# A change to a kernel

A Trainium2 kernel in raw Bass. Each change is traced through the code before it is run; then its result is given, and at the end why.

## The inputs

From the reference program:

~~~python
D_MODEL = 1024
BATCH = 1
SEQ = 256
DEPTH = 2
DEC_BATCH = 8
DEC_SEQ = 8
PAST_LEN = 1024
PAGE_SIZE = 128
H_A = 4
DK_A = 64
DV_A = 128
RET_CHUNK = 128
H_B = 4
DH_B = 64
DIL_PATTERNS = ((128, 1), (512, 4), (2048, 16))
WIN_MAX = 2048
H_C = 4
DQK_C = 32
DV_C = 64
H_X = 4
DH_X = D_MODEL // H_X
N_MEM = 256
D_FF = 2816
N_BUCKETS = 32
MAX_DISTANCE = 128
BLOCK = 128
ROPE_BASE = 10000.0
LN_EPS = 1e-5
RMS_EPS = 1e-6
NEG_INF = -1e30
DEEPNORM_ALPHA = (2 * DEPTH) ** 0.25
DEEPNORM_BETA = (8 * DEPTH) ** -0.25
IN_SPLITS = (H_A * DK_A, H_A * DK_A, H_A * DV_A, H_A * DV_A, H_B * DH_B, H_B * DH_B, H_B * DH_B, H_C * 2 * DQK_C, H_C * 2 * DQK_C, H_C * DV_C)
D_IN = sum(IN_SPLITS)
D_MIX = H_A * DV_A + H_B * DH_B + H_C * DV_C
kernel_name = "hybrid_ret_dilated_diff_step"
~~~

The reference program's inputs, by name, type and shape:

~~~text
x_prompt: float32 [1, 256, 1024]
x_sample: float32 [8, 8, 1024]
mem_prompt: float32 [1, 256, 1024]
cache_diff_k: float32 [80, 2, 128, 4, 64]
cache_diff_v: float32 [80, 2, 128, 4, 64]
cache_win_k: float32 [8, 2, 1024, 4, 64]
cache_win_v: float32 [8, 2, 1024, 4, 64]
state_ret: float32 [8, 2, 4, 64, 128]
cache_mem_k: float32 [8, 2, 256, 4, 256]
cache_mem_v: float32 [8, 2, 256, 4, 256]
page_table: int32 [8, 8]
w_in: float32 [2, 1024, 3072]
w_out: float32 [2, 1024, 1024]
diff_lambda: float32 [2, 4, 32]
diff_subln_g: float32 [2, 64]
rel_bias: float32 [32, 8]
w_xq: float32 [2, 1024, 1024]
w_xk: float32 [2, 1024, 1024]
w_xv: float32 [2, 1024, 1024]
w_xo: float32 [2, 1024, 1024]
ffn1_in: float32 [2, 1024, 5632]
ffn1_out: float32 [2, 2816, 1024]
ffn2_in: float32 [2, 1024, 5632]
ffn2_out: float32 [2, 2816, 1024]
ln_g: float32 [2, 4, 1024]
ln_b: float32 [2, 4, 1024]
~~~

## The kernel

This version passes the check below. Parts that the changes do not touch are left out, as marked.

~~~python
import math
from contextlib import ExitStack
import numpy as np
import concourse.bass as bass
from concourse import mybir
F32 = mybir.dt.float32
F32R = mybir.dt.float32r
I32 = mybir.dt.int32
ALU = mybir.AluOpType
ACT = mybir.ActivationFunctionType
AX = mybir.AxisListType
P = 128
D = 1024
KD = D // P
SEQ, DB, DT = 256, 8, 8
NS = DB * DT
T = SEQ + NS
L = 2
PAST, PAGE = 1024, 128
NPG = PAST // PAGE
# ... lines 21 to 28 left out
ALPHA = (2 * L) ** 0.25
# ... lines 30 to 32 left out
XSCALE = 256.0 ** -0.5
# ... lines 34 to 39 left out
H_FM, H_TM, H_OUT, H_MK, H_MV, H_XQ, H_XO = 0, 8, 24, 32, 40, 48, 56
assert SLOTS % RING == 0
MIXER = [(k, i) for k in ("diff_dec", "win_dec", "win_pro", "diff_pro") for i in range(4)]
CROSS = [(k, i) for k in ("cross_dec", "cross_pro") for i in range(4)]
ITEMS = MIXER + CROSS
# ... lines 45 to 50 left out
class Signal:
    def __init__(self, sem, per_layer, first=0):
        self.sem, self.per_layer, self.first = sem, per_layer, first
    def upto(self, layer, n):
        return layer * self.per_layer + (self.first + n)
def view(ap, dims):
    ap = ap[:]
    return bass.AP(ap.tensor, ap.offset, [list(ap.ap[0])] + [list(d) for d in dims])
def build(nc, a, o):
    ctx = ExitStack()
    with ctx:
# ... lines 62 to 65 left out
        def signal(name, per_layer, first=0):
            return Signal(sem(name), per_layer, first)
        ring = sb("ring", [P, RING, 2048])
        cache_at = nc.sbuf_base
        cache = sb("cache", [P, 4, 2048])
        xT_at = nc.sbuf_base
        x_pad = sb("xT", [P, KD * T + 64])
        yT = sb("yT", [P, KD, T])
        tok_at = nc.sbuf_base
        tok = sb("tok", [P, 3, 1024])
        xT = x_pad[:, 0:KD * T].rearrange("p (k t) -> p k t", k=KD)
# ... lines 77 to 102 left out
        heads_w = sb("heads_w", [64, 256])
        token_d = sb("token_d", [P, 4, NS])
        token_w = sb("token_w", [64, 4, NS])
        gate = sb("gate", [P, 2, T])
        params = sb("params", [P, L, 130])
        cur = sb("cur", [P, 130])
        subg = sb("subg", [P, L, 64])
        curg = sb("curg", [P, 64])
# ... lines 111 to 113 left out
        mean_var = sb("mean_var", [P, 3, 2])
        lnst = sb("lnst", [P, 3, 3])
        pt = sb("pt", [1, DB * NPG], I32)
        ps = ctx.enter_context(nc.psum_tensor("ps", [P, 8, 512], F32))
# ... lines 118 to 123 left out
        x_high, x_low = (t[:, 0:KD * T].rearrange("p (k t) -> p k t", k=KD) for t in (xh_pad, xl_pad))
# ... lines 125 to 136 left out
        tflat = tok[:, :, :].rearrange("p a b -> p (a b)")
        rp = [tflat[:, 768 * i:768 * (i + 1)].rearrange("p (g h d) -> p g h d", g=3, h=8) for i in range(4)]
        ytok = tflat[:, 0:2304].rearrange("p (g c) -> p g c", g=3)
# ... lines 140 to 145 stand in the diff
        qTs = arena[0:64, 1536:1792].rearrange("p (h t) -> p h t", h=HX)
        kTs = arena[0:64, 1792:2048].rearrange("p (h t) -> p h t", h=HX)
# ... lines 148 to 173 left out
        v_ready = [signal(f"v_ready{i}", 16 * (4 * NPG + 8)) for i in range(2)]
# ... lines 175 to 183 left out
        cur_done = signal("cur_done", 1)
# ... lines 185 to 189 left out
        lo_x = signal("lo_x", 16)
# ... lines 191 to 198 left out
        res_done = signal("res_done", 32)
        tok_psum = signal("tok_psum", 8)
# ... lines 201 to 208 stand in the diff
        fm_psum = signal("fm_psum", 4)
        fm_done = signal("fm_done", 8)
# ... lines 211 to 216 left out
        e_done = signal("e_done", NI)
        p_done = signal("p_done", NI)
# ... lines 219 to 224 stand in the diff
        rt_dve = signal("rt_dve", 2)
        k_decayed = signal("k_decayed", 1)
# ... lines 227 to 246 left out
        qx_psum = signal("qx_psum", 4)
# ... lines 248 to 253 left out
        def banks(b, r0, r1, n):
            return view(ps[r0:r1, b, 0:1], [[1, n]])
        def layer_of(ap, l):
            return ap[bass.ds(l, 1)].rearrange("a p c -> (a p) c")
        def half_done(eng, l, q):
# ... lines 259 to 261 left out
            for s, first, before in ((out_psum, H_XO, 4), (qx_psum, H_XQ, 0), (mv_psum, H_MV, 0), (mk_psum, H_MK, 0),
                                     (out_psum, H_OUT, 0), (tm_psum, H_TM, 0), (fm_psum, H_FM, 0)):
                if q >= first:
                    eng.wait_ge(s.sem, s.upto(l, before + (q - first) // 2 + 1))
                    return
        passed = {e: sem(f"passed_{e}") for e in ("sp", "pe", "dve")}
        def wait_apart(eng, name, awaited, value):
            eng.wait_ge(awaited, value)
            eng.sem_inc(passed[name], 1)
# ... lines 271 to 279 left out
        def _(sp):
            for dst, name in BIAS:
                sp.dma_start(dst, a[name]).then_inc(bias_in, 16)
            sp.dma_start(xT[:], a["x"]).then_inc(x_in, 16)
            for dst, name, n in ((lamv, "diff_lambda", L * 128), (subg, "diff_subln_g", L * 64)):
                sp.dma_start(view(dst, [[1, n]]), bass.AP(a[name].tensor, 0, [[0, P], [1, n]])).then_inc(small_in, 16)
# ... lines 286 to 290 left out
            sp.dma_start(hank[:, :, :], bass.AP(a["brow"].tensor, OFF - 255, [[1, P], [NU, NH], [1, 256]])).then_inc(hank_in, 16)
# ... lines 292 to 297 left out
            with sp.Fori(0, L) as l:
# ... lines 299 to 304 left out
                def pages(numbers, what, ready, slot0):
                    for b2 in range(2):
                        for pg in range(NPG):
                            src = a[what][bass.ds(numbers[b2][pg], 1), bass.ds(l, 1)].rearrange("a b p c -> (a b p) c")
                            sp.dma_start(cache[:, slot0 + b2, 256 * pg:256 * pg + 256], src).then_inc(ready[b2].sem, 16)
                def diff_keys(numbers, before):
                    if before:
                        wait_apart(sp, "sp", s_psum.sem, s_psum.upto(l, before))
                    pages(numbers, "dk", k_ready, 0)
                def diff_values(numbers, before):
                    if before:
                        wait_apart(sp, "sp", o_psum.sem, o_psum.upto(l, before))
                    pages(numbers, "dv", v_ready, 2)
                def pair(name, used, before, g, ready, slot0, n):
                    sp.wait_ge(used.sem, used.upto(l, before) + g)
                    for b2 in range(2):
                        src = a[name][bass.ds(l, 1), bass.ds(g * 2 + b2, 1)].rearrange("a b p c -> (a b p) c")
                        sp.dma_start(cache[:, slot0 + b2, 0:n], src).then_inc(ready[b2].sem, 16)
                def win_keys(g):
                    pair("wk", s_psum, 4, g, k_ready, 0, 2 * WK)
                def win_values(g):
# ... lines 326 to 333 stand in the diff
                    sp.dma_start(o["fm"][bass.ds(l, 1)].rearrange("a p c t -> (a p) c t"),
                                 view(fm[:, 2, 0:1], [[4 * T, 2], [1, 2 * T]])).then_inc(out_prj.sem, 16)
                    sp.dma_start(o["tm"][bass.ds(l, 1)].rearrange("a p g c -> (a p) g c"),
                                 view(tmat(0, P, 0, 1536, 1), [[2048, 3], [1, 512]])).then_inc(out_prj.sem, 16)
# ... lines 338 to 341 left out
                for g in range(1, 4):
                    numbers.append(page_numbers(g))
                    diff_keys(numbers[g], g)
                    if g == 1:
                        outputs_of_projections()
                        sp.dma_start(view(s_dec, [[1, 2048]]), layer_of(a["state"], l)).then_inc(st_in.sem, 16)
# ... lines 348 to 351 left out
                with sp.Fori(1, 4) as g:
                    win_keys(g)
# ... lines 354 to 360 stand in the diff
                sp.dma_start(layer_of(o["s_dec"], l), view(s_dec, [[1, 2048]])).then_inc(out_st.sem, 16)
                sp.wait_ge(y_done.sem, y_done.upto(l, 1))
                sp.wait_ge(out_prj.sem, out_prj.upto(l, 32))
                sp.dma_start(memT, a["memT"]).then_inc(mem_in.sem, 16)
# ... lines 365 to 372 stand in the diff
                sp.dma_start(layer_of(o["mv"], l), view(mvt, [[1, 2048]])).then_inc(out_mem.sem, 16)
            sp.wait_ge(x_act.sem, x_act.upto(L - 1, 16))
            sp.wait_ge(x_dve.sem, x_dve.upto(L - 1, 16))
            sp.dma_start(o["x"], xT[:]).then_inc(out_x, 16)
# ... lines 377 to 381 left out
        def _(pool):
# ... lines 383 to 401 left out
        def _(pe):
# ... lines 403 to 419 left out
            mm(ps[:, 2, 0:DT], sel_d, hank_d[:, 1024:1032], start=True, stop=True).then_inc(set_pe, 1)
# ... lines 421 to 424 left out
            mm(ps[0:64, 2, 0:DT], sel_w, hank_w[:, 1024:1032], start=True, stop=True).then_inc(set_pe, 1)
            pe.wait_ge(set_dve, 5)
            with pe.Fori(0, L) as l:
# ... lines 428 to 434 left out
                def ffn_in(u):
                    wait_apart(pe, "pe", lo_x.sem, lo_x.upto(l, 12 * u + 4))
# ... lines 437 to 473 left out
                def half_slot(q):
# ... lines 475 to 486 stand in the diff
                        yield m
                def blocks(q0, high, low, step, groups, banks_of, free, even):
                    for n, bank0 in enumerate(banks_of):
                        for j in range(4):
                            wh, wl = half_slot(q0 + 4 * n + j)
                            if j == 0:
                                free(n)
                            for i in range(2):
                                c = slice(512 * i, 512 * i + 512)
                                for g in range(groups):
                                    at = (2 * j + i) * step + P * g
                                    xh, xl = high[:, at:at + P], low[:, at:at + P]
                                    out, first, end = ps[:, bank0 + g, :], j == 0 and i == 0, j == 3 and i == 1
                                    mm(out, xh, wh[:, c], start=first, stop=False)
                                    mm(out, xh, wl[:, c], start=False, stop=False)
                                    last = mm(out, xl, wh[:, c], start=False, stop=end)
                            last.then_inc((w_used if j % 2 else even).sem, 1)
                def project(u, q0):
                    def free(m):
                        if m >= 2:
                            pe.wait_ge(res_done.sem, res_done.upto(l, 8 * u + m - 1))
                    for m in chunks(q0, x_high, x_low, T, free, out_psum):
                        if m:
# ... lines 510 to 518 stand in the diff
                        for g in range(3):
                            w = min(P, T - P * g)
                            last = tr(ps[:, m % 2, P * g:P * g + w], tok[0:w, g, P * m:P * m + P])
                        last.then_inc(xt_psum.sem, 1)
                def projections():
# ... lines 524 to 530 stand in the diff
                            pe.wait_ge(tm_dve.sem, tm_dve.upto(l, 3 * (n - 1)))
                    blocks(H_TM, xh_pad, xl_pad, T, 3, (2, 5, 2, 5), block_read, tm_psum)
                def memory():
                    pe.wait_ge(lo_mem.sem, lo_mem.upto(l, 2))
                    def free(m):
                        if m >= 2:
                            pe.wait_ge(mk_act.sem, mk_act.upto(l, m - 1))
                    for _ in chunks(H_MK, mem_high, mem_low, 256, free, mk_psum):
# ... lines 539 to 545 left out
                def cache_in(ready, s, b2):
                    r = ready[b2]
                    pe.wait_ge(r.sem, r.upto(l, 16 * (NPG * min(s + 1, 4) + max(s - 3, 0))))
                def scores(i, first):
# ... lines 550 to 573 left out
                    elif kind in ("win_pro", "diff_pro"):
                        maps = 1 if kind == "win_pro" else 2
                        for m in range(maps):
                            r, w = 64 * (n % 2) + 32 * m, 64 // maps
                            q0, k0 = (0, 2) if kind == "win_pro" else (4, 6)
# ... lines 579 to 594 left out
                def transposes(i, first):
# ... lines 596 to 598 left out
                    for b in range(BATCHES[i]):
# ... lines 600 to 614 left out
                        elif kind == "cross_pro":
                            for qb in range(2):
                                for kb in range(2):
                                    last = tr(ps[:, 6, 256 * kb + P * qb:256 * kb + P * qb + P],
                                              p[:, 256 * qb + P * kb:256 * qb + P * kb + P])
# ... lines 620 to 622 left out
                        last.then_inc(t_psum.sem, 1)
                def values(i, first):
# ... lines 625 to 631 stand in the diff
                        for b2 in range(2):
                            cache_in(v_ready, n if kind == "diff_dec" else 4 + n, b2)
                            for k in range(nk + 1):
# ... lines 635 to 637 left out
                                else:
                                    lhs, rhs = t[:, at:at + w], cache[:, 2 + b2, 256 * k:256 * k + 256]
# ... lines 640 to 645 left out
                    elif kind == "diff_pro":
                        v = [tmat(0, P, kb, 1792 + 64 * n, 64) for kb in range(2)]
                        mm(ps[:, 7, 0:64], t[:, 0:128], v[0], start=True, stop=True)
# ... lines 649 to 663 stand in the diff
                                last = mm(ps[:, 7, 256 * cc:256 * cc + 256],
# ... lines 665 to 676 stand in the diff
                    for b, at in ((0, 0), (1, 256)):
                        for c in range(2):
# ... lines 679 to 750 left out
                        last.then_inc(y_psum.sem, 1)
                    pe.wait_ge(y_low.sem, y_low.upto(l, 7))
# ... lines 753 to 759 stand in the diff
                pe.wait_ge(tm_dve.sem, tm_dve.upto(l, 9))
                pe.wait_ge(q_built.sem, q_built.upto(l, 1))
                attention(0, len(MIXER))
                retention()
# ... lines 764 to 774 stand in the diff
                pe.wait_ge(o_done.sem, o_done.upto(l, NI))
# ... lines 776 to 781 left out
        def _(act):
            fn = nc.scalar.activation
            act.sem_inc(x_act.sem, 1)
            act.wait_ge(x_in, 16)
            fn(x_high, xT, ACT.Copy).then_inc(hi_x.sem, 4)
            act.wait_ge(set_dve, 2)
            fn(small[:, 4:8], small[:, 0:4], ACT.Exp).then_inc(set_act, 1)
            with act.Fori(0, L) as l:
                def high_weights(f, s, add=0):
# ... lines 791 to 796 left out
                    fn(w_high[:, pos % 2, 0:n], ring[:, pos % RING, 0:n], ACT.Copy).then_inc(hi_w.sem, 1)
                high_weights(0, 0)
                high_weights(0, 1)
                act.wait_ge(cur_done.sem, cur_done.upto(l, 1))
                def ffn_gate(u):
                    def chunk(j, i):
                        act.wait_ge(a_psum.sem, a_psum.upto(l, NF * u + j + 1) + i)
                        fn(gate[:, j % 2, :], ps[:, 2 * (j % 2), 0:T], ACT.Silu).then_inc(silu_done.sem, 1)
# ... lines 805 to 814 left out
                def high_x(u, pair):
# ... lines 816 to 821 stand in the diff
                    if q % 2 == 0:
                        r = w_ready[pos % RING]
                        act.wait_ge(r.sem, r.upto(l, 16 * (pos // RING + 1)))
                    if q in (H_FM, H_FM + 1):
# ... lines 826 to 830 left out
                    fn(m_high[place][:, q % 2, :], ring[:, pos % RING, 1024 * (q % 2):1024 * (q % 2) + 1024], ACT.Copy)\
                        .then_inc(hi_m.sem, 1)
                def norm(u, fill=None, before=()):
                    for q in before:
                        high_half(q)
                    if u == 2:
                        high_weights(1, 0)
                        high_weights(1, 1)
# ... lines 839 to 846 stand in the diff
                        act.wait_ge(xt_psum.sem, xt_psum.upto(l, 8 * u + m + 1))
                        fn(xT[:, m, :], ps[:, 0, 0:T], ACT.Identity, bias=cur[:, 64 + 8 * u + m:65 + 8 * u + m], scale=cur[:, 8 * u + m:8 * u + m + 1]
                           ).then_inc(x_act.sem, 1)
                        if m:
                            high_x(u, m // 2 - 1)
                    high_x(u, 3)
                def memory():
                    for m in range(KD):
# ... lines 855 to 857 left out
                        fn(mkT[:, m, :], ps[:, m % 2, 0:256], ACT.Copy).then_inc(mk_act.sem, 1)
                    for q in range(H_MV + 2, H_XQ + 2):
                        high_half(q)
                def exponentials(i):
# ... lines 862 to 868 left out
                    for j, (r0, r1, at, w) in enumerate(parts):
                        cross = kind[:5] == "cross"
                        src = banks(b0, r0, r1, 512)[:, at:at + w] if cross else p[r0:r1, at:at + w]
                        last = fn(p[r0:r1, at:at + w], src, ACT.Exp, bias=st[r0:r1, 4 + j:5 + j],
                                  scale=XSCALE if cross else 1.0, accum_out=st[r0:r1, 8 + j:9 + j])
# ... lines 874 to 897 left out
                for m in range(8):
                    high_half(H_FM + m + 2)
                    half_done(act, l, H_FM + m)
                    scale = {0: 64 ** -0.5, 2: 32 ** -0.5}.get(m // 2, 1.0)
                    fn(fm[:, m, :], ps[:, m % 2, 0:T], ACT.Copy, scale=scale).then_inc(fm_done.sem, 1)
# ... lines 903 to 905 left out
                for g in range(3):
                    w = min(P, T - P * g)
                    fn(tmat(0, w, g, 1024, 512), ps[0:w, 2 + g, :], ACT.Silu).then_inc(tm_act.sem, 1)
                attention(0, len(MIXER))
                for b, dst, scale in ((0, qTp, 1.0), (1, kTp, 0.125)):
                    act.wait_ge(rt_psum.sem, rt_psum.upto(l, b + 1))
                    fn(view(dst, [[1, 512]]), ps[:, b, :], ACT.Copy, scale=scale).then_inc(rt_act.sem, 1)
# ... lines 913 to 920 left out
                fn(view(s_pro, [[1, 512]]), ps[0:64, 0, :], ACT.Copy).then_inc(st_act.sem, 1)
# ... lines 922 to 924 left out
                fn(small[:, 24:48], small[:, 0:24], ACT.Sqrt).then_inc(rsd_done.sem, 1)
                act.wait_ge(out_st.sem, out_st.upto(l, 32))
                act.wait_ge(y_done.sem, y_done.upto(l, 1))
                for i, c in enumerate((0, 1, 2, 3, 6, 7)):
                    act.wait_ge(y_psum.sem, y_psum.upto(l, i + 1))
                    fn(x_high[:, c, :], ps[:, i % 2, 0:T], ACT.Copy).then_inc(y_high.sem, 1)
                fn(x_high[:, 4:6, :], xT[:, 4:6, :], ACT.Copy).then_inc(y_high.sem, 1)
# ... lines 932 to 934 left out
                for i in range(2):
                    fn(mem_high[:, 4 * i:4 * i + 4, :], memT[:, 4 * i:4 * i + 4, :], ACT.Copy).then_inc(hi_mem.sem, 1)
# ... lines 937 to 939 left out
                for m in range(KD):
# ... lines 941 to 944 left out
                    fn(qc[:, m, :, DT * (m // 2):DT * (m // 2) + DT],
                       ps[:, m % 2, SEQ:T].rearrange("p (b t) -> p b t", b=DB), ACT.Copy).then_inc(qx_act.sem, 1)
# ... lines 947 to 951 left out
        def _(dve):
            V = nc.vector
            dve.sem_inc(x_dve.sem, 1)
# ... lines 955 to 970 left out
            V.tensor_tensor(brow, banks(0, 0, NH, NU), counts, ALU.add).then_inc(set_dve, 1)
# ... lines 972 to 979 left out
            V.tensor_copy(view(bias_pro[:, 0, 0:1], [[1, 2048]]), banks(3, 0, P, 2048)).then_inc(set_dve, 1)
            dve.wait_ge(set_pe, 3)
            V.tensor_copy(bias_dd[:], banks(0, 0, P, PAST))
            V.tensor_tensor(view(bias_dn[:, 0, 0:1], [[DT, 32], [1, DT]]), view(ps[:, 2, 0:1], [[0, 32], [1, DT]]),
                            view(mask_d[:, 0, 0:1], [[1, 32], [0, DT]]), ALU.add).then_inc(set_dve, 1)
# ... lines 985 to 987 left out
            V.tensor_tensor(view(bias_wn[:, 0, 0:1], [[DT, 32], [1, DT]]), view(ps[0:64, 2, 0:1], [[0, 32], [1, DT]]),
                            view(mask_w[:, 0, 0:1], [[1, 32], [0, DT]]), ALU.add).then_inc(set_dve, 1)
            dve.wait_ge(set_act, 1)
            for i in range(L):
                own_step(V.tensor_tensor(params[:, i, 128:129], small[:, 5 + 2 * i:6 + 2 * i], small[:, 4 + 2 * i:5 + 2 * i],
                                         ALU.subtract))
                own_step(V.tensor_tensor(params[:, i, 128:129], params[:, i, 128:129], lconst[:, i:i + 1], ALU.subtract))
                V.scalar_tensor_tensor(params[:, i, 129:130], lconst[:, 5:6], params[:, i, 128:129], lconst[:, 4:5],
                                       ALU.mult, ALU.add)
                own_step(V.tensor_scalar(subg[:, i, :], subg[:, i, :], lconst[:, 2 + i:3 + i], None, ALU.mult))
            dve.wait_ge(const_in, 16 * len(CONSTS))
            with dve.Fori(0, L) as l:
                step = [0]
                def link(ins, alone=False):
                    step[0] += 1
                    ins.then_inc(dve_step.sem, 1)
                    if alone:
# ... lines 1005 to 1013 stand in the diff
                    n = 2048 if s < NF else 11 * P
                    dve.wait_ge(hi_w.sem, hi_w.upto(l, FFN_SLOTS * f + s + 1) + add)
                    V.tensor_tensor(w_low[:, pos % 2, 0:n], ring[:, pos % RING, 0:n],
                                    w_high[:, pos % 2, 0:n].bitcast(F32), ALU.subtract).then_inc(lo_w.sem, 1)
                def low_half(q):
                    pos, place = POS_MIX + q // 2, int(q >= H_XO)
                    dve.wait_ge(hi_m.sem, hi_m.upto(l, q + 1))
                    V.tensor_tensor(m_low[place][:, q % 2, :], ring[:, pos % RING, 1024 * (q % 2):1024 * (q % 2) + 1024],
                                    m_high[place][:, q % 2, :].bitcast(F32), ALU.subtract).then_inc(lo_m.sem, 1)
                def low_x(u, pair):
                    dve.wait_ge(hi_x.sem, hi_x.upto(l, 4 * u + pair + 1))
                    c = slice(2 * pair, 2 * pair + 2)
                    V.tensor_tensor(x_low[:, c, :], xT[:, c, :], x_high[:, c, :].bitcast(F32), ALU.subtract)\
                        .then_inc(lo_x.sem, 1)
                def ffn_gate(u, pos0):
                    def chunk(j, i):
# ... lines 1030 to 1032 left out
                        V.tensor_tensor(h, h, ps[:, 2 * (j % 2) + 1:2 * (j % 2) + 2, 0:T], ALU.mult).then_inc(prod_done.sem, 1)
# ... lines 1034 to 1051 left out
                def norm(u, scale, ready, fill=None, after=None):
                    for m in range(KD):
                        ready(m)
                        V.scalar_tensor_tensor(yT[:, m, :], ps[:, m % 2, 0:T], scale, yT[:, m, :], ALU.mult, ALU.add)\
                            .then_inc(res_done.sem, 1)
                        if after:
                            after(m)
                        if m == 6:
                            dve.wait_ge(tok_psum.sem, tok_psum.upto(l, 2 * u + 1))
                            statistics(0)
                    dve.wait_ge(tok_psum.sem, tok_psum.upto(l, 2 * u + 2))
                    link(statistics(1), alone=True)
                    for g in range(3):
                        w = min(P, T - P * g)
                        last = V.bn_aggr(mean_var[0:w, g, :], bn[0:w, g, :, :].rearrange("p a b -> p (a b)"))
                    link(last)
                    V.tensor_scalar(lnst[:, :, 0], mean_var[:, :, 1], LN_EPS, None, ALU.add).then_inc(var_done.sem, 1)
                    dve.wait_ge(sd_done.sem, sd_done.upto(l, u + 1))
# ... lines 1070 to 1096 stand in the diff
                            low_weights(f, NF + 2 * m + 2)
                        dve.wait_ge(w_used.sem, w_used.upto(l, (POS_FFN1, POS_FFN2)[f] + NF + 2 * m + 2))
                    def after(m):
                        if m < KD - 1:
                            low_weights(f, NF + 2 * m + 3)
                    return ready, after
                def square_out(q0):
                    return lambda m: half_done(dve, l, q0 + m)
# ... lines 1105 to 1133 left out
                def maxima(i):
# ... lines 1135 to 1157 left out
                    else:
# ... lines 1159 to 1161 left out
                        V.tensor_scalar(st[0:r1, 4:4 + k], st[0:r1, 0:k], -XSCALE, None, ALU.mult).then_inc(m_done.sem, 1)
# ... lines 1163 to 1184 left out
                def outputs(i):
                    kind, n = ITEMS[i]
                    dve.wait_ge(o_psum.sem, o_psum.upto(l, i + 1))
                    if kind == "diff_dec":
                        last = V.tensor_tensor(own_d[n], ps[:, 7, 0:256], heads_d[:], ALU.mult)
                    elif kind == "win_dec":
                        last = V.tensor_tensor(own_w[n], ps[0:64, 7, 0:256], heads_w[:], ALU.mult)
                    elif kind == "win_pro":
                        r = 64 * (n % 2)
                        last = V.tensor_copy(xT[r:r + 64, 4 + n // 2, 0:256], ps[r:r + 64, 7, 0:256])
                    elif kind == "diff_pro":
                        last = V.tensor_copy(ytok[:, 0:2, 512 + 64 * n:576 + 64 * n],
                                             ps[:, 7, 0:128].rearrange("p (g e) -> p g e", g=2))
                    else:
                        if kind == "cross_dec":
                            c, t, w = slice(0, KD), slice(SEQ + 16 * n, SEQ + 16 * n + 16), 128
                        else:
                            c, t, w = slice(2 * n, 2 * n + 2), slice(0, SEQ), 512
                        out = ps[:, 7, 0:w].rearrange("p (c t) -> p c t", c=c.stop - c.start)
# ... lines 1204 to 1209 stand in the diff
                    for i in range(first, end):
                        if i + 1 < end:
                            maxima(i + 1)
# ... lines 1213 to 1219 stand in the diff
                    dve.wait_ge(out_prj.sem, out_prj.upto(l, 32))
                    for g in range(2):
                        V.tensor_tensor(kd[:, g, :, :], view(tmat(0, P, g, 256, 1), [[64, HX], [1, 64]]),
                                        view(kdec[:, g, 0:1], [[1, HX], [0, 64]]), ALU.mult)
                    V.tensor_tensor(kx[:, :, :, :], view(tmat(0, NS, 2, 256, 1), [[64, HX], [0, DB], [1, 64]]),
                                    view(kmask[:, 0, 0:1], [[DB, HX], [1, DB], [0, 64]]), ALU.mult).then_inc(k_decayed.sem, 1)
                    dve.wait_ge(rt_psum.sem, rt_psum.upto(l, 3))
                    V.tensor_copy(view(qTs, [[1, 256]]), ps[0:64, 2, 0:256])
                    V.tensor_tensor(qx[:, :, :, :], view(ps[:, 2, 0:1], [[64, HX], [0, 4], [1, NS]]), qdec[:], ALU.mult)\
                        .then_inc(rt_dve.sem, 1)
                    dve.wait_ge(rt_psum.sem, rt_psum.upto(l, 4))
                    V.tensor_scalar(view(kTs, [[1, 256]]), ps[0:64, 3, 0:256], 0.125, None, ALU.mult).then_inc(rt_dve.sem, 1)
# ... lines 1232 to 1278 left out
                def between_out(m):
                    low_half(H_OUT + m + 2)
                    if m in (4, 5):
                        i = m - 4
                        dve.wait_ge(hi_mem.sem, hi_mem.upto(l, i + 1))
                        V.tensor_tensor(mem_low[:, 4 * i:4 * i + 4, :], memT[:, 4 * i:4 * i + 4, :],
                                        mem_high[:, 4 * i:4 * i + 4, :].bitcast(F32), ALU.subtract).then_inc(lo_mem.sem, 1)
                def memory():
                    for q in range(H_MK + 2, H_MV + 6):
                        low_half(q)
                    for n in range(2):
# ... lines 1290 to 1292 left out
                        if n == 0:
                            for q in range(H_MV + 6, H_XQ + 2):
                                low_half(q)
                def between_xo(m):
                    if m < 6:
                        low_half(H_XO + m + 2)
                    else:
                        low_weights(1, m - 6)
                for pair in range(4):
# ... lines 1302 to 1310 stand in the diff
                for j in range(4):
                    low_half(H_TM + j + 2)
                spread_queries()
                for n in range(3):
                    for g in range(3):
# ... lines 1316 to 1319 left out
                        if H_TM + 4 * n + 6 + g < H_OUT:
                            low_half(H_TM + 4 * n + 6 + g)
# ... lines 1322 to 1329 left out
                V.memset(view(tok[:, 0, 0:1], [[1, 2048]]), 0.0).then_inc(qc_zero.sem, 1)
# ... lines 1331 to 1336 left out
                ready, after = ffn_out(1)
                norm(3, 0.5, ready, after=after)
                assert step[0] == DVE_STEPS, step[0]
def constants():
# ... lines 1341 to 1363 left out
    for kind, rows, maps in (("d", 64, 2), ("w", 32, 1)):
        r = np.arange(2 * rows)
        head, b2 = r % rows // (DT * maps), r // rows
# ... lines 1367 to 1384 left out
    pair = np.arange(4)
# ... lines 1386 to 1405 left out
def kernel(**inputs):
# ... lines 1407 to 1464 left out
    bk, ck, bv, cv = fm[0], fm[1], tm[:, :, 0:256], tm[:, :, 256:512]
# ... lines 1466 to 1476 left out
~~~

## The check

Each version is built for the chip and then run in the instruction-level simulator with its race detector on. The run must end, and the outputs must be finite and agree with the reference within bounds. A version can fail by a data race, a semaphore race, a deadlock, NaN or inf, wrong values, a read of memory that it has not written, or a refusal by the build. The simulator fills memory that was never written with NaN and refuses most reads of bytes that still belong to an earlier tile.

## Change 1, to the kernel above

~~~diff
--- before.py
+++ after.py
@@ -140,6 +140,7 @@
         qc = tflat[:, 0:2048].rearrange("p (c b r) -> p c b r", c=KD, b=DB)
         prob = [arena[:, 0:1088], arena[:, 1088:2176]]
         pT = [arena[:, 2176:3328], arena[:, 3328:4480]]
+        own_x = [t[0:64, 128:1152] for t in pT]
         kd = arena[:, 0:512].rearrange("p (g h d) -> p g h d", g=2, h=HX)
         qTp = arena[:, 512:1024].rearrange("p (c t) -> p c t", c=2)
         kTp = arena[:, 1024:1536].rearrange("p (c t) -> p c t", c=2)
@@ -201,8 +202,8 @@
         var_done = signal("var_done", 4)
         sd_done = signal("sd_done", 4)
         par_done = signal("par_done", 4)
-        norm_dve = signal("norm_dve", 4)
-        norm_act = signal("norm_act", 4)
+        norm_dve = signal("norm_dve", 8)
+        norm_act = signal("norm_act", 8)
         xt_psum = signal("xt_psum", 32)
         x_act = signal("x_act", 16, 1)
         x_dve = signal("x_dve", 16, 1)
@@ -219,6 +220,8 @@
         t_psum = signal("t_psum", NB)
         t_done = signal("t_done", NB)
         o_psum = signal("o_psum", NI)
+        xv_psum = signal("xv_psum", 4)
+        xv_done = signal("xv_done", 4)
         o_done = signal("o_done", NI)
         rt_psum = signal("rt_psum", 4)
         rt_act = signal("rt_act", 2)
@@ -326,8 +329,8 @@
                     pair("wv", o_psum, 4, g, v_ready, 2, 2 * WK)
                 def cross_keys(g, before):
                     pair("ck", s_psum, before, g, k_ready, 0, 2048)
-                def cross_values(g, before):
-                    pair("cv", o_psum, before, g, v_ready, 2, 2048)
+                def cross_values(g, used, before):
+                    pair("cv", used, before, g, v_ready, 2, 2048)
                 def outputs_of_projections():
                     sp.wait_ge(fm_done.sem, fm_done.upto(l, 8))
                     sp.wait_ge(tm_dve.sem, tm_dve.upto(l, 9))
@@ -354,7 +357,7 @@
                     win_values(g - 1)
                 cross_keys(0, 8)
                 win_values(3)
-                cross_values(0, 8)
+                cross_values(0, o_psum, 8)
                 wait_apart(sp, "sp", st_act.sem, st_act.upto(l, 1))
                 sp.dma_start(layer_of(o["s_pro"], l), view(s_pro, [[1, 512]])).then_inc(out_st.sem, 16)
                 sp.wait_ge(st_dve.sem, st_dve.upto(l, 4))
@@ -365,8 +368,8 @@
                 cross_keys(1, len(MIXER))
                 with sp.Fori(2, 4) as g:
                     cross_keys(g, len(MIXER))
-                    cross_values(g - 1, len(MIXER))
-                cross_values(3, len(MIXER))
+                    cross_values(g - 1, xv_psum, 0)
+                cross_values(3, xv_psum, 0)
                 sp.wait_ge(mk_act.sem, mk_act.upto(l, 8))
                 sp.dma_start(layer_of(o["mk"], l), view(mkT, [[1, 2048]])).then_inc(out_mem.sem, 16)
                 sp.wait_ge(mv_dve.sem, mv_dve.upto(l, 4))
@@ -475,12 +478,17 @@
                     pe.wait_ge(lo_m.sem, lo_m.upto(l, q + 1))
                     place = int(q >= H_XO)
                     return m_high[place][:, q % 2, :], m_low[place][:, q % 2, :]
-                def chunks(q0, high, low, n, free, even):
+                def chunks(q0, high, low, n, free, even, x_at=None):
                     for m in range(KD):
                         wh, wl = half_slot(q0 + m)
                         free(m)
+                        if m < 2 and x_at is not None:
+                            x = x_dve if m else x_act
+                            pe.wait_ge(x.sem, x.upto(l, x_at))
                         for k in range(KD):
                             c = slice(k * P, (k + 1) * P)
+                            if m == 0 and k % 2 == 0 and x_at is not None:
+                                pe.wait_ge(lo_x.sem, lo_x.upto(l, x_at + k // 2 + 1))
                             last = three(ps[:, m % 2, 0:n], wh[:, c], wl[:, c], high[:, k, :], low[:, k, :],
                                          k == 0, k == KD - 1)
                         last.then_inc((w_used if m % 2 else even).sem, 1)
@@ -510,9 +518,10 @@
                             back_to_tokens(u, m - 1)
                     back_to_tokens(u, KD - 1)
                 def back_to_features(u):
-                    pe.wait_ge(norm_dve.sem, norm_dve.upto(l, u + 1))
-                    pe.wait_ge(norm_act.sem, norm_act.upto(l, u + 1))
                     for m in range(KD):
+                        if m % 4 == 0:
+                            pe.wait_ge(norm_dve.sem, norm_dve.upto(l, 2 * u + m // 4 + 1))
+                            pe.wait_ge(norm_act.sem, norm_act.upto(l, 2 * u + m // 4 + 1))
                         if m >= 2:
                             x = x_dve if m % 2 else x_act
                             pe.wait_ge(x.sem, x.upto(l, 4 * u + m // 2))
@@ -524,7 +533,7 @@
                     def free(m):
                         if m >= 2:
                             pe.wait_ge(fm_done.sem, fm_done.upto(l, m - 1))
-                    for _ in chunks(H_FM, x_high, x_low, T, free, fm_psum):
+                    for _ in chunks(H_FM, x_high, x_low, T, free, fm_psum, 4):
                         pass
                     def block_read(n):
                         if n >= 2:
@@ -625,7 +634,7 @@
                     kind, n = ITEMS[i]
                     t = pT[i % 2]
                     pe.wait_ge(t_done.sem, t_done.upto(l, BEFORE[i] + BATCHES[i]))
-                    if i > first:
+                    if i > first and kind != "cross_dec":
                         pe.wait_ge(o_done.sem, o_done.upto(l, i))
                     if kind in ("diff_dec", "win_dec"):
                         nk, w, v0 = (8, 64, 256) if kind == "diff_dec" else (6, 32, 0)
@@ -649,15 +658,19 @@
                         mm(ps[:, 7, 64:128], t[:, 128:256], v[0], start=True, stop=False)
                         last = mm(ps[:, 7, 64:128], t[:, 256:384], v[1], start=False, stop=True)
                     elif kind == "cross_dec":
-                        for c in range(KD):
-                            for b2 in range(2):
-                                if c == 0:
-                                    cache_in(v_ready, 8 + n, b2)
+                        bank = 1 + 3 * (i % 2)
+                        if n >= 2:
+                            pe.wait_ge(xv_done.sem, xv_done.upto(l, n - 1))
+                        for b2 in range(2):
+                            cache_in(v_ready, 8 + n, b2)
+                            r = 32 * b2
+                            for c in range(2):
                                 for kb in range(2):
-                                    q = 64 * kb + 32 * b2 + DT * (c // 2)
-                                    last = mm(ps[:, 7, 16 * c + DT * b2:16 * c + DT * b2 + DT],
-                                              cache[:, 2 + b2, 1024 * kb + P * c:1024 * kb + P * c + P],
-                                              t[:, q:q + DT], start=(kb == 0), stop=(kb == 1))
+                                    last = mm(ps[r:r + 32, bank + c, :], t[:, 64 * kb + r:64 * kb + r + 32],
+                                              cache[:, 2 + b2, 1024 * kb + 512 * c:1024 * kb + 512 * c + 512],
+                                              start=(kb == 0), stop=(kb == 1))
+                        last.then_inc(xv_psum.sem, 1)
+                        return
                     else:
                         for cc in range(2):
                             for kb in range(2):
@@ -665,12 +678,22 @@
                                           mvt[:, kb, 256 * n + P * cc:256 * n + P * cc + P],
                                           t[:, 256 * kb:256 * kb + 256], start=(kb == 0), stop=(kb == 1))
                     last.then_inc(o_psum.sem, 1)
+                def own_heads(i, first):
+                    pe.wait_ge(xv_done.sem, xv_done.upto(l, ITEMS[i][1] + 1))
+                    if i > first:
+                        pe.wait_ge(o_done.sem, o_done.upto(l, i))
+                    for c in range(KD):
+                        last = mm(ps[:, 7, 16 * c:16 * c + 16], own_x[i % 2][:, P * c:P * c + P], token_w[:, 0, 0:16],
+                                  start=True, stop=True)
+                    last.then_inc(o_psum.sem, 1)
                 def attention(first, end):
                     scores(first, first)
                     for i in range(first, end):
                         if i + 1 < end:
                             scores(i + 1, first)
                         transposes(i, first)
+                        if i > first and ITEMS[i - 1][0] == "cross_dec":
+                            own_heads(i - 1, first)
                         values(i, first)
                 def retention():
                     pe.wait_ge(o_done.sem, o_done.upto(l, len(MIXER)))
@@ -753,7 +776,6 @@
                 ffn_in(0)
                 project_ffn(0, 0)
                 back_to_features(0)
-                pe.wait_ge(lo_x.sem, lo_x.upto(l, 8))
                 projections()
                 pe.wait_ge(fm_done.sem, fm_done.upto(l, 8))
                 pe.wait_ge(tm_act.sem, tm_act.upto(l, 3))
@@ -764,11 +786,10 @@
                 project(1, H_OUT)
                 memory()
                 back_to_features(1)
-                pe.wait_ge(lo_x.sem, lo_x.upto(l, 12))
                 def free(m):
                     if m >= 2:
                         pe.wait_ge(qx_act.sem, qx_act.upto(l, m - 1))
-                for _ in chunks(H_XQ, x_high, x_low, T, free, qx_psum):
+                for _ in chunks(H_XQ, x_high, x_low, T, free, qx_psum, 8):
                     pass
                 pe.wait_ge(qx_act.sem, qx_act.upto(l, 8))
                 attention(len(MIXER), NI)
@@ -816,6 +837,7 @@
                     act.wait_ge(x_act.sem, x_act.upto(l, 4 * u + pair + 1))
                     act.wait_ge(x_dve.sem, x_dve.upto(l, 4 * u + pair + 1))
                     c = slice(2 * pair, 2 * pair + 2)
+                    fn(yT[:, c, :], xT[:, c, :], ACT.Copy, scale=ALPHA)
                     fn(x_high[:, c, :], xT[:, c, :], ACT.Copy).then_inc(hi_x.sem, 1)
                 def high_half(q):
                     pos, place = POS_MIX + q // 2, int(q >= H_XO)
@@ -839,8 +861,9 @@
                     act.wait_ge(var_done.sem, var_done.upto(l, u + 1))
                     fn(lnst[:, :, 1], lnst[:, :, 0], ACT.Sqrt).then_inc(sd_done.sem, 1)
                     act.wait_ge(par_done.sem, par_done.upto(l, u + 1))
-                    fn(tok[:, 1, :], banks(4, 0, P, 1024), ACT.Identity, bias=lnst[:, 1, 2:3],
-                       scale=lnst[:, 1, 1:2]).then_inc(norm_act.sem, 1)
+                    for i in range(2):
+                        fn(tok[:, 1, 512 * i:512 * i + 512], ps[:, 4 + i, :], ACT.Identity, bias=lnst[:, 1, 2:3],
+                           scale=lnst[:, 1, 1:2]).then_inc(norm_act.sem, 1)
                     if fill:
                         fill()
                     for m in range(0, KD, 2):
@@ -1005,9 +1028,6 @@
                         wait_apart(dve, "dve", dve_step.sem, dve_step.upto(l, step[0]))
                     else:
                         dve.wait_ge(dve_step.sem, dve_step.upto(l, step[0]))
-                V.tensor_copy(cur[:], params[:, bass.ds(l, 1), :].rearrange("p a c -> p (a c)"))
-                V.tensor_copy(curg[:], subg[:, bass.ds(l, 1), :].rearrange("p a c -> p (a c)")).then_inc(cur_done.sem, 1)
-                wait_apart(dve, "dve", cur_done.sem, cur_done.upto(l, 1))
                 neglam, sign = cur[:, 128:129], cur[:, 129:130]
                 def low_weights(f, s, add=0):
                     pos = (POS_FFN1, POS_FFN2)[f] + s
@@ -1070,27 +1090,22 @@
                     link(V.reciprocal(lnst[:, :, 1], lnst[:, :, 1]))
                     V.scalar_tensor_tensor(lnst[:, :, 2], mean_var[:, :, 0], -1.0, lnst[:, :, 1], ALU.mult, ALU.mult)\
                         .then_inc(par_done.sem, 1)
-                    for g in (0, 2):
-                        w = min(P, T - P * g)
-                        last = V.tensor_scalar(tok[0:w, g, :], banks(2 + 2 * g, 0, w, 1024), mean_var[0:w, g, 0:1],
-                                               lnst[0:w, g, 1:2], ALU.subtract, ALU.mult)
-                    last.then_inc(norm_dve.sem, 1)
+                    for i in range(2):
+                        for g in (0, 2):
+                            w = min(P, T - P * g)
+                            last = V.tensor_scalar(tok[0:w, g, 512 * i:512 * i + 512], ps[0:w, 2 + 2 * g + i, :],
+                                                   mean_var[0:w, g, 0:1], lnst[0:w, g, 1:2], ALU.subtract, ALU.mult)
+                        last.then_inc(norm_dve.sem, 1)
                     if fill:
                         fill()
                     for m in range(1, KD, 2):
                         dve.wait_ge(xt_psum.sem, xt_psum.upto(l, 8 * u + m + 1))
                         V.tensor_scalar(xT[:, m, :], ps[:, 1, 0:T], cur[:, 8 * u + m:8 * u + m + 1],
                                         cur[:, 64 + 8 * u + m:65 + 8 * u + m], ALU.mult, ALU.add).then_inc(x_dve.sem, 1)
-                        if m > 1:
-                            residual(u, m // 2 - 1)
-                    residual(u, 3)
-                def residual(u, pair):
-                    dve.wait_ge(x_dve.sem, x_dve.upto(l, 4 * u + pair + 1))
-                    dve.wait_ge(x_act.sem, x_act.upto(l, 4 * u + pair + 1))
-                    c = slice(2 * pair, 2 * pair + 2)
-                    V.tensor_scalar(yT[:, c, :], xT[:, c, :], ALPHA, None, ALU.mult)
+                        if m > 1 and u < 3:
+                            low_x(u, m // 2 - 1)
                     if u < 3:
-                        low_x(u, pair)
+                        low_x(u, 3)
                 def ffn_out(f):
                     def ready(m):
                         if m < KD - 1:
@@ -1204,6 +1219,13 @@
                         link(V.tensor_copy(x_high[:, c, t], out))
                         last = V.tensor_tensor(x_low[:, c, t], out, x_high[:, c, t].bitcast(F32), ALU.subtract)
                     last.then_inc(o_done.sem, 1)
+                def own_heads(i):
+                    n = ITEMS[i][1]
+                    dve.wait_ge(xv_psum.sem, xv_psum.upto(l, n + 1))
+                    for c in range(2):
+                        last = V.tensor_tensor(own_x[i % 2][:, 512 * c:512 * c + 512], ps[0:64, 1 + 3 * (i % 2) + c, :],
+                                               view(heads_w[:, 128 * c:128 * c + 1], [[64, 2], [0, 256]]), ALU.mult)
+                    last.then_inc(xv_done.sem, 1)
                 def attention(first, end):
                     maxima(first)
                     normalise(first)
@@ -1213,7 +1235,12 @@
                         elif end == NI:
                             low_half(H_XO)
                             low_half(H_XO + 1)
-                        outputs(i)
+                        if i > first and ITEMS[i - 1][0] == "cross_dec":
+                            outputs(i - 1)
+                        if ITEMS[i][0] == "cross_dec":
+                            own_heads(i)
+                        else:
+                            outputs(i)
                         if i + 1 < end:
                             normalise(i + 1)
                 def retention():
@@ -1302,9 +1329,14 @@
                     low_x(-1, pair)
                 low_weights(0, 0)
                 low_weights(0, 1)
+                dve.wait_ge(x_act.sem, x_act.upto(l, 0))
+                V.tensor_copy(cur[:], params[:, bass.ds(l, 1), :].rearrange("p a c -> p (a c)"))
+                V.tensor_copy(curg[:], subg[:, bass.ds(l, 1), :].rearrange("p a c -> p (a c)")).then_inc(cur_done.sem, 1)
+                wait_apart(dve, "dve", cur_done.sem, cur_done.upto(l, 1))
                 ffn_gate(0, POS_FFN1)
                 ready, after = ffn_out(0)
-                norm(0, 0.5, ready, lambda: (low_half(H_FM), low_half(H_FM + 1)), after)
+                norm(0, 0.5, ready, lambda: low_half(H_FM), after)
+                low_half(H_FM + 1)
                 V.memset(tmat(64, P, 2, 0, 2048), 0.0)
                 for q in range(H_FM + 2, H_TM + 2):
                     low_half(q)
~~~

### Trace

1. The diff in order.
   - `own_x`: rows 0:64, columns 128:1152 of both `pT` halves.
   - `norm_dve`, `norm_act`: 8 per layer instead of 4. New `xv_psum`, `xv_done`: 4 per layer.
   - SP `cross_values` takes the semaphore it waits on.
   - PE `chunks` gains `x_at`, with waits on `x_act`, `x_dve`, `lo_x`. `back_to_features` waits per half of `tok`.
   - PE `cross_dec` values: 32-row outputs in banks 1,2 or 4,5, then `own_heads` into bank 7.
   - Two whole `lo_x` waits removed.
   - ACT `high_x` now writes `yT`; the ACT normalisation is in two halves.
   - DVE: the `cur`/`curg` copies move; normalisation in halves; `residual` removed; `own_heads` added; `low_half(H_FM + 1)` leaves the fill.

2. Norm counts. Per norm, DVE increments `norm_dve` twice (i=0,1) and ACT increments `norm_act` twice, so four norms give 8. PE waits for `2u+1` at m=0 and `2u+2` at m=4. Blocks m=0..3 read `tok` columns 0:512, which is half 0; m=4..7 read 512:1024, half 1. The halves read banks 2,3 (g=0), 4,5 (g=1) and 6,7 (g=2), while PE writes banks 0,1. The residual reads of banks 0,1 precede the first `norm_dve` on the strict FIFO of DVE. Closed.

3. `chunks` with `x_at`. For u=0, `x_at=4`: `x_act.upto(l, 4)` is 16l+5, the count after four even blocks plus the initial 1. Bank 0 was read by ACT and bank 1 by DVE, and m=0 waits on `x_act`, m=1 on `x_dve`. `lo_x` stands at 4 after `low_x(-1, ...)`; the waits at k=0,2,4,6 are 5,6,7,8, each covering features 2·pair and 2·pair+1. For `x_at=8` they are 9..12. The blocks for `H_TM` come after all four waits. Every `lo_x` increment follows a `hi_x` wait, so `x_high` is covered as well. Closed.

4. Can the new `low_x` inside the DVE loop lock up? At m=3 DVE has already incremented `x_dve` to 4u+2, then waits for `hi_x` of pair 0. ACT gives that after its m=2 block and `x_dve` 4u+1 (DVE m=1). PE block m=2 needs only `x_act` 4u+1. At m=5 DVE waits for pair 1, after ACT m=4. At m=7, pair 2, then pair 3 after the loop. Each PE wait (m=5 needs `x_dve` 4u+2) is met before the DVE wait that could hold it. `low_half(H_FM + 1)` comes afterwards; PE needs it only at m=1 of the projection. No cycle.

5. `yT` written by ACT. Who still reads it? The transposes of `back_to_tokens` on PE precede the `xt_psum` increments that ACT has waited on, and matmuls complete in program order. DVE's own writes precede those transposes. Next reader: `scalar_tensor_tensor(yT[:, m, :], ...)` of the next norm on DVE. For u=0,1,2 DVE waits for `hi_x` in `low_x`; the `yT` instruction precedes the incrementing one on ACT, a strict FIFO. For u=3 the guard is `low_x(-1, pair)` in the next layer. The declaration of `hi_x` is left out, but the initial increment of 4 fits an offset of 4, giving waits 16l+1..4, which the four increments of the previous norm 3 meet. Later overwriting of `xT` by DVE (`win_pro`) also follows these waits.

6. `cur` moved. ACT reads `cur` in norm 3 of the previous layer. The new `dve.wait_ge(x_act.sem, x_act.upto(l, 0))` is 16l+1: one initial increment plus 16 per finished layer, so all ACT reads are over. At l=0 `act.sem_inc(x_act.sem, 1)` meets it. ACT waits for `cur_done` only after `high_weights(0, 0)` and `(0, 1)`, which the preceding `low_weights` need. `low_x` and `low_weights` use no `cur`. Closed.

7. Cross decode values. Items 16..19, n=0..3, banks 1,2 / 4,5 / 1,2 / 4,5. Output rows r=0 and r=32, K=128, M=32, N=512: one bank and a legal quadrant start. Each (quadrant, bank) group runs kb=0 start, kb=1 stop, uninterrupted; the Trainium skill's PSUM page has `first_mm` clear bits per bank and written quadrant, so the groups do not harm each other. Stationary columns `64*kb + r` cover heads 0..3 by 8 tokens, as the old `q` did. n=2 waits `xv_done` 1, n=3 waits 2: the readers of the reused banks are done. For n=0,1 the earlier readers of 1,2,4,5 are norm 1 (waited in `back_to_features`) and the query copies (`qx_act` 8). The score bank `b0` is assigned in left-out lines; the printed cross read `banks(b0, ..., 512)` spans one bank.

8. DVE `own_heads`. Bank c holds features 512c..512c+511, that is heads 2c and 2c+1. The mask view starts at 128c, steps 64 twice, and repeats 256: masks of heads 2c, 2c+1. Output and PSUM input have shape [64, 512], the mask [64, 2, 256]; each has 512 elements per partition in the same order. Does the builder demand equal shapes? Printed calls usually match shapes explicitly, and the Trainium skill does not say, so this stays a risk without a line behind it. Only one input is in PSUM, so the engine rule holds. All 64 rows and 1024 columns of `own_x` are written before PE reads.

9. PE `own_heads`. For c=0..7, `own_x[...][:, 128c:128c+128]` against `token_w[:, 0, 0:16]` gives 128 features by 16 tokens at columns 16c, the shape `outputs` reads. The fill of `token_w` is left out; the printed row order (32 rows per b2, head, token) suits a selector for 8·b2+t.

10. Sequence. PE: values 16 (`xv_psum` 1); scores 18, transposes 17, own_heads 16 (`o_psum` 17), values 17. DVE: own_heads 16 (`xv_done` 1), normalise 17, maxima 18, outputs 16 (`o_done` 17), own_heads 17. Transposes 17 need normalise 17, which precedes outputs 16, so no cycle. Last trip: i=20 runs own_heads 19 after `o_done` 19, then values 20 waits for `o_done` 20, given by outputs 19, which DVE issues just before outputs 20. Four decode outputs remain, so the `link` count for `DVE_STEPS` is unchanged.

11. `own_x` overlap. Decode `pT` reads use columns 0:128, clear of `own_x`. Item 20 is `cross_pro` and uses columns 0:512 of `pT[0]`; its copy follows transposes 20, issued after own_heads 18 has read `own_x[0]`. Item 21 follows own_heads 19 likewise. DVE writing `own_x[0]` for item 18 waits for `xv_psum` 3, past own_heads 16. Columns 512:1152 of each half are newly used in this phase; other `arena` overlays are in left-out lines and cannot be judged.

12. SP. `cross_values(1, xv_psum, 0)` waits 4l+1, values 16 finished with cache slots 2,3; g=3 waits 4l+3. Item 16 loads under the old `o_psum` 8. Waiting on `o_psum` there would only have been later. `k_ready` and `v_ready` counts are untouched.

13. The riskiest access is `own_x` inside `pT`, closed by the PE order own_heads(i-1) before the transposes of i+1, together with `xv_done`. The mixed mask shape and unseen overlays leave modest doubt. No printed line yields a fault; the forecast is a pass.

Verdict before the run: it passes the check (chance of passing: 82 in 100).

### Result

The version passed the check.

## Why change 1 passed

A near version failed with a data race:

~~~text
RaceCondition: Single-core race (core 0)
WRITE(cur) without proper synchronization with prior op READ(cur) which is Activation instruction #382, but this WRITE is only synchronized with Activation instructions through #379.
Prior Instruction I-7508 : ACT Activation wait:S[xt_psum]>=R[Activation_tmp_7243] out=[dt.float32@xT_set+1920:[[2624, 128], [1, 320]]] in=[dt.float32@ps_set:[[4096, 128], [1, 320]], dt.float32@cur_set+94:[[130, 128], [1, 1]], dt.float32@cur_set+30:[[130, 128], [1, 1]], 0] func=ActivationFunctionType.Identity  update:S[x_act]++1
[cut]
~~~

From that version to this one (the hunks that bear on the fault; 11 others are left out):

~~~diff
--- before.py
+++ after.py
@@ -1012,7 +1029,4 @@
                     else:
                         dve.wait_ge(dve_step.sem, dve_step.upto(l, step[0]))
-                V.tensor_copy(cur[:], params[:, bass.ds(l, 1), :].rearrange("p a c -> p (a c)"))
-                V.tensor_copy(curg[:], subg[:, bass.ds(l, 1), :].rearrange("p a c -> p (a c)")).then_inc(cur_done.sem, 1)
-                wait_apart(dve, "dve", cur_done.sem, cur_done.upto(l, 1))
                 neglam, sign = cur[:, 128:129], cur[:, 129:130]
                 def low_weights(f, s, add=0):
@@ -1304,4 +1330,8 @@
                 low_weights(0, 0)
                 low_weights(0, 1)
+                dve.wait_ge(x_act.sem, x_act.upto(l, 0))
+                V.tensor_copy(cur[:], params[:, bass.ds(l, 1), :].rearrange("p a c -> p (a c)"))
+                V.tensor_copy(curg[:], subg[:, bass.ds(l, 1), :].rearrange("p a c -> p (a c)")).then_inc(cur_done.sem, 1)
+                wait_apart(dve, "dve", cur_done.sem, cur_done.upto(l, 1))
                 ffn_gate(0, POS_FFN1)
                 ready, after = ffn_out(0)
~~~

It holds. The fragile place is the layer boundary on DVE. The old `residual(u, 3)` waited for `x_act` in every norm, u=3 included. The change replaces it with `low_x` under `if u < 3`, so norm 3 now ends on DVE without any wait for ACT's last reads of `cur`.

The near version still copied `params` into `cur` at the top of the layer. Its message names ACT reading `cur` at 94 and 30 while writing `xT` at 1920. 1920/320 = 6, 30 = 8·3+6 and 94 = 64+30, so this is norm 3, m=6. The write was ordered only through Activation #379, and the read is #382.

Here the copy stands after `low_x(-1, pair)` and `dve.wait_ge(x_act.sem, x_act.upto(l, 0))`. That value is 16l+1: the initial increment plus 16 per finished layer, hence all ACT reads of `cur`. `low_x(-1, 3)` likely orders it too, since ACT issues `hi_x` after those reads; either guard alone is not run.

The deciding rule comes from the message: overwriting `cur` needs a wait that covers its last reader on another engine. The Trainium skill's overview page agrees that engines synchronize only through semaphores.

On a chip. No chip run of this version is shown, and a pass in the simulator leaves that open.

The trace in hindsight. The forecast was right. Step 6 decided it: it found 16l+1 and ACT's norm 3 reads of `cur`, though it did not say that removing `residual` had taken the old guard away. Step 13 ranked `own_x` above it.

Step 10, "Last trip: i=20": the loop runs to NI = 24, so the last trip is i=23; i=20 is the last one that calls `own_heads`, and its counts are right.

The pass settles the doubts of steps 8 (mask shape), 9 (`token_w` contents) and 11 (`arena` overlays) for the checker. Step 5 guessed the offset of `hi_x`; step 7 left the score bank `b0` to unprinted lines.

To carry over. When a change drops or replaces the last step of a loop body that waited on another engine, look at what the next iteration overwrites first (here `cur`) and find a wait whose count covers that engine's last read.
